# A change to a kernel

A Trainium2 kernel in raw Bass. Each change is traced through the code before it is run; then its result is given, and at the end why.

## The inputs

From the reference program:

~~~python
D_MODEL = 1024
BATCH = 1
SEQ = 512
DEPTH = 2
GRID_W = 64
CTX_LEN = 256
N_AB = (DEPTH + 1) // 2
N_C = DEPTH // 2
A_HEADS = 8
A_KV_HEADS = 2
A_HEAD_DIM = 64
A_WIDTH = A_HEADS * A_HEAD_DIM
A_KV_WIDTH = A_KV_HEADS * A_HEAD_DIM
WINDOW = 128
Q_BLOCK = WINDOW
ROPE_BASE = 10000.0
B_WIDTH = D_MODEL // 2
CONV_W = 3
AB_IN_WIDTH = 2 * A_WIDTH + 2 * A_KV_WIDTH + 4 * B_WIDTH
AB_OUT_WIDTH = A_WIDTH + B_WIDTH
C_HEADS = 8
C_KEY_DIM = 128
C_VAL_DIM = D_MODEL // C_HEADS
C_F_WIDTH = C_HEADS * C_KEY_DIM
C_I_WIDTH = C_HEADS * C_VAL_DIM
C_IN_WIDTH = 3 * C_F_WIDTH + 2 * C_I_WIDTH
CHUNK = 32
DEEPNORM_ALPHA = (2 * DEPTH) ** 0.25
DEEPNORM_BETA = (8 * DEPTH) ** -0.25
LN_EPS = 1e-5
RMS_EPS = 1e-6
HEAD_DIM = 64
N_ATTN_HEADS = 8
N_KV_GROUPS = 2
GQA_RATIO = N_ATTN_HEADS // N_KV_GROUPS
ATTN_WIDTH = N_ATTN_HEADS * HEAD_DIM
N_MLP_GROUPS = 8
MLP_WIDTH = N_MLP_GROUPS * HEAD_DIM
MIX_WIDTH = ATTN_WIDTH + MLP_WIDTH
KV_WIDTH = N_KV_GROUPS * HEAD_DIM
N_BRANCH = 3
def setup_inputs(seed=0):
    out = dict(first_inputs(seed))
    for name, value in second_inputs(seed + 1).items():
        if name != "x":
            out[name + "_2"] = value
    return out
def setup_inputs(seed=0):
    import zlib
    import numpy as np
    out = dict(_drawn_inputs(seed))
    spreads = {}
    factors = {'ctx': 4.593,
     'sink_ab': 64.0,
     'gnorm_c': 8.0,
     'cmp_b1_2': 3.194,
     'gmlp_ln_g_2': 4.847,
     'gmlp_ln_b_2': 24.143,
     'conv_b_2': 2.672,
     'ple_norm_g_2': 7.341,
     'cmp_b2_2': 2.941}
    for name, (base, spread) in spreads.items():
        noise = np.random.default_rng([zlib.crc32(name.encode()), seed]).standard_normal(out[name].shape)
        drawn = base * np.exp(spread * noise) if base else spread * noise
        out[name] = __import__('jax').numpy.asarray(drawn.astype(out[name].dtype))
    for name, factor in factors.items():
        out[name] = (out[name] * factor).astype(out[name].dtype)
    return out
~~~

## The kernel

This version passes the check below. Parts that the changes do not touch are left out, as marked.

~~~python
import numpy as np
from contextlib import ExitStack
import concourse.bass as bass
from concourse import mybir
P = 128
D = 1024
L = 512
LC = 256
T = L + LC
KT = D // P
HD = 64
NH = 8
# ... lines 13 to 16 left out
FF = 2816
FT = FF // P
NCMP = 31
UNIT = 2048
# ... lines 21 to 61 left out
class Sems:
    def __init__(self, nc, es, tag):
# ... lines 64 to 70 left out
        self.pe_tile = sem("pe_tile")
        self.act_out = sem("act_out")
        self.dve_out = sem("dve_out")
# ... lines 74 to 88 left out
        self.weights = sem("weights")
# ... lines 90 to 123 left out
        self.sigmoid = sem("sigmoid")
        self.kept = sem("kept")
        self.joined = sem("joined")
# ... lines 127 to 129 left out
def program(nc, d):
    f32, f32r, bf16 = mybir.dt.float32, mybir.dt.float32r, mybir.dt.bfloat16
    A = mybir.ActivationFunctionType
    O = mybir.AluOpType
    AX = mybir.AxisListType.X
    es = ExitStack()
    with es:
# ... lines 137 to 144 left out
        psb = es.enter_context(nc.psum_tensor("ps", [P, 8 * 512], f32))
        X = xb_[:, :].rearrange("p (k t) -> p k t", k=KT)
        PS = psb[:, :].rearrange("p (b n) -> p b n", b=8)
# ... lines 148 to 268 left out
        def stage_start():
# ... lines 270 to 281 left out
            with nc.Block() as block:
                @block.sync
                def _(sp):
# ... lines 285 to 295 left out
                    for i, ks in enumerate(chunks):
                        sp.dma_start(X[:, ks, 0:L], d["xT"][:, ks, :]).then_inc(x_arrived[i], 16)
                        sp.dma_start(X[:, ks, L:T], d["ctxT"][:, ks, :]).then_inc(x_arrived[i], 16)
# ... lines 299 to 355 left out
                    def link(ins):
                        steps[0] += 1
                        ins.then_inc(S.dve_step, 1)
                        dve.wait_ge(S.dve_step, steps[0])
# ... lines 360 to 458 left out
                    def link(ins):
                        steps[0] += 1
                        ins.then_inc(S.dve_step, 1)
                        dve.wait_ge(S.dve_step, steps[0])
# ... lines 463 to 506 left out
        def stage_ab_attention():
# ... lines 508 to 519 left out
            for n in range(NQ):
                loc = list(range(max(0, n - 1), min(NB - 1, n + 1) + 1)) if n < NB else []
                for rp in range(2):
                    G = 2 * n + rp
# ... lines 524 to 532 left out
            def region(u):
                G, part, cs, ks = units[u]
# ... lines 535 to 544 left out
            with nc.Block() as block:
# ... lines 546 to 549 left out
                def _(pe):
                    def scores(u):
                        G, part, cs, ks = units[u]
# ... lines 553 to 572 left out
                    def flip(u):
                        G, part, cs, ks = units[u]
# ... lines 575 to 582 left out
                    def mix(u):
                        G, part, cs, ks = units[u]
# ... lines 585 to 613 left out
                def _(act):
                    def exps(u):
                        G, part, cs, ks = units[u]
# ... lines 617 to 628 left out
                    def joint(G):
                        act.wait_ge(S.decays, G + 1)
                        nc.scalar.activation(parts(joint_w, G), parts(joint_w, G), A.Exp).then_inc(S.weights, 1)
                    def copy(u):
                        G, part, cs, ks = units[u]
# ... lines 634 to 659 left out
                def _(dve):
                    steps = [0]
                    def link(ins):
                        steps[0] += 1
                        ins.then_inc(S.dve_step, 1)
                        dve.wait_ge(S.dve_step, steps[0])
                    def shift(u):
                        G, part, cs, ks = units[u]
# ... lines 668 to 685 left out
                    def coefficients(G):
                        dve.wait_ge(S.probs, last_of[G] + 1)
                        dve.wait_ge(S.weights, G + 1)
# ... lines 689 to 695 left out
                    def norm(u):
                        G, part, cs, ks = units[u]
# ... lines 698 to 704 left out
                    def out(u):
                        G, part, cs, ks = units[u]
# ... lines 707 to 728 left out
        def stage_mid():
# ... lines 730 to 739 left out
            rstd, padded_, picks_ = c(T), c(KT * 32), c(2)
# ... lines 741 to 750 left out
            with nc.Block() as block:
                @block.sync
                def _(sp):
# ... lines 754 to 757 left out
                    def weights(n):
# ... lines 759 to 811 left out
                def _(pe):
# ... lines 813 to 845 left out
                    def mean(who):
                        if who:
                            pe.wait_ge(S.joined, 1)
# ... lines 849 to 952 left out
                def _(dve):
                    steps = [0]
                    def link(ins):
                        steps[0] += 1
                        ins.then_inc(S.dve_step, 1)
                        dve.wait_ge(S.dve_step, steps[0])
                    def join(i):
                        who, k = i // KT, i % KT
                        dve.wait_ge(S.pe_tile, i + 1)
                        x = X[:, k, spans[who]]
                        nc.vector.scalar_tensor_tensor(x, bank(i), modv(0, 2, who, k), x, O.mult, O.add)\
                            .then_inc(S.dve_out, 1)
# ... lines 965 to 978 left out
                    def norm(who, k):
                        x = X[:, k, spans[who]]
                        nc.vector.tensor_tensor(x, x, rstd[:, spans[who]], O.mult).then_inc(S.normed, 1)
# ... lines 982 to 1028 left out
                    nc.vector.tensor_tensor(total[:, 0:LC], total[:, 0:LC], X[:, 7, L:T], O.add).then_inc(S.joined, 1)
# ... lines 1030 to 1050 left out
        def stage_out1():
# ... lines 1052 to 1055 left out
            with nc.Block() as block:
# ... lines 1057 to 1085 left out
                def _(dve):
                    tiles_in.on_dve(dve)
                    for i in range(KT):
# ... lines 1089 to 1092 left out
                        nc.vector.scalar_tensor_tensor(X[:, i, 0:L], PS[:, 2 * (i % 4), :], modv(1, 2, 0, i),
                                                       X[:, i, 0:L], O.mult, O.add).then_inc(S.dve_out, 1)
        def stage_layer_norm(l, W, sq, tmp, start=None):
# ... lines 1096 to 1099 left out
            with nc.Block() as block:
# ... lines 1101 to 1119 left out
                def _(act):
                    for k in range(KT):
                        act.wait_ge(S.dve_out, k + 1)
                        nc.scalar.activation(sq[:, k, 0:W], X[:, k, 0:W], A.Square).then_inc(S.squares, 1)
# ... lines 1124 to 1180 left out
        def stage_c():
# ... lines 1182 to 1195 left out
            with nc.Block() as block:
# ... lines 1197 to 1205 left out
                def _(dve):
                    steps = [0]
                    def link(ins):
                        steps[0] += 1
                        ins.then_inc(S.dve_step, 1)
                        dve.wait_ge(S.dve_step, steps[0])
# ... lines 1212 to 1223 left out
                    def decays(t, dr):
# ... lines 1225 to 1227 left out
                        if t:
                            dve.wait_ge(S.keys, u - 1)
                            dve.wait_ge(S.weights, u - 1)
# ... lines 1231 to 1263 left out
                    def keys(h):
                        for lev in range(LEV):
# ... lines 1266 to 1273 left out
                            last = nc.vector.tensor_tensor(yr, br[:, :, 0:1].to_broadcast([P, n, B]), kr, O.subtract)
                        last.then_inc(S.levels_y, 1)
                    def states(h):
                        if h:
                            dve.wait_ge(S.chunk_out, NB * h)
                        dve.wait_ge(S.weights, 2 * h + 2)
# ... lines 1280 to 1293 left out
                    def weigh(h):
# ... lines 1295 to 1303 left out
                        nc.vector.tensor_tensor(zv_, zv_, q.unsqueeze(1).to_broadcast([P, LEV, L]), O.mult)\
                            .then_inc(S.levelled, 1)
                    def masks(h, n):
# ... lines 1307 to 1317 left out
                        nc.vector.copy_predicated(am[i % 2].rearrange("p (b c) -> p b c", b=4),
                                                  block_mask.bitcast(mybir.dt.uint32).rearrange("p (b c) -> p b c", b=4),
                                                  near_sum.unsqueeze(1).to_broadcast([P, 4, 32])).then_inc(S.summed, 1)
                    def scale(h):
# ... lines 1322 to 1324 left out
                        nc.vector.tensor_tensor(scaled_o.rearrange("p (n c) -> p n c", n=NB),
                                                PS[:, 7, :].rearrange("p (n c) -> p n c", n=NB),
                                                ssq[:, 2, h, :].unsqueeze(2).to_broadcast([P, NB, P]), O.mult)\
# ... lines 1328 to 1354 left out
                def _(act):
                    steps = [0]
                    def link(ins):
                        steps[0] += 1
                        ins.then_inc(S.act_step, 1)
                        act.wait_ge(S.act_step, steps[0])
# ... lines 1361 to 1398 left out
                    def decay_weights(h):
                        if h:
                            act.wait_ge(S.chunk_out, NB * h)
                        for dr in range(2):
                            act.wait_ge(S.exponents, 2 * h + dr + 1)
                            nc.scalar.activation(buf_eb[dr], buf_b[dr][:, 0:L], A.Exp).then_inc(S.weights, 1)
# ... lines 1405 to 1454 left out
                def _(pe):
# ... lines 1456 to 1479 left out
                    def flip_keys(h):
# ... lines 1481 to 1484 left out
                        for dr in range(2):
                            pe.wait_ge(S.state_keys, 2 * h + dr + 1)
                            for i, a in enumerate([L, L + P] + [b * P for b in order(dr)[0:2]]):
# ... lines 1488 to 1597 left out
        rstd = c(2 * L).rearrange("p (g t) -> p g t", g=2)
        cg = c(NCG)
        fbuf_at = c.at
        fbuf = c(KT * L).rearrange("p (k t) -> p k t", k=KT)
# ... lines 1602 to 1624 left out
        hid = c(FT * L).rearrange("p (j t) -> p j t", j=FT)
# ... lines 1626 to 1696 left out
        def layer2(layer):
            layer_now[0] = layer
            base = NU2 * layer
            xt = [X[:, k, 0:L] for k in range(KT)]
            def stage_front():
# ... lines 1702 to 1717 left out
                rms = rstd[:, 0, :]
                jobs = [("kvc", "D"), ("q0", "D"), ("q1", "D"), ("ksw", "D"), ("rot_q0", "D"), ("zv0", "A"),
# ... lines 1720 to 1722 left out
                at = {name: i for i, (name, _) in enumerate(jobs)}
# ... lines 1724 to 1730 left out
                def emptied(name):
                    who = jobs[at[name]][1]
                    return who, sum(w == who for _, w in jobs[:at[name] + 1])
                def both(v):
                    return v.unsqueeze(1).to_broadcast([P, 2, L])
                with nc.Block() as block:
# ... lines 1737 to 1754 left out
                    def _(pe):
                        def begin(name):
                            i = at[name]
                            if i >= 3:
                                who, n = emptied(jobs[i - 3][0])
# ... lines 1760 to 1799 left out
                        def rotate(name, tiles, n):
                            begin(name)
                            for s, x in enumerate(tiles):
# ... lines 1803 to 1897 left out
                        for n in range(NB):
                            m = constb("cmp")[:, n * 32:(n + 1) * 32].unsqueeze(1).to_broadcast([P, 8, 32])
# ... lines 1900 to 1904 left out
                        pe.wait_ge(S.weights, 1)
# ... lines 1906 to 1911 left out
                    def _(act):
# ... lines 1913 to 1917 left out
                        def finished(name):
                            act.wait_ge(S.pe_tile, at[name] + 1)
# ... lines 1920 to 1924 left out
                        for k in range(KT):
                            if k % 2 == 0:
                                nc.scalar.activation(squares_of[:, k:k + 2, :], X[:, k:k + 2, 0:L], A.Square)\
# ... lines 1928 to 1939 left out
                        for b in range(2):
                            finished(f"zv{b}")
# ... lines 1942 to 1950 left out
                        finished("gate")
# ... lines 1952 to 1958 left out
                        finished("fold")
# ... lines 1960 to 1964 left out
                        for i in range(NB):
                            last = nc.scalar.activation(gates[:, i, :], pair("fold")[:, 1, 24 * i:24 * i + 24],
                                                        A.Sigmoid, scale=rtok[:, i:i + 1])
# ... lines 1968 to 1976 left out
                        nc.scalar.activation(ef, ef, A.Exp).then_inc(S.weights, 1)
                        finished("vt")
# ... lines 1979 to 1982 left out
                        finished("turn")
# ... lines 1984 to 1986 left out
                    def _(dve):
                        steps = [0]
                        def link(ins):
                            steps[0] += 1
                            ins.then_inc(S.dve_step, 1)
                            dve.wait_ge(S.dve_step, steps[0])
                        def low(n):
                            stream2.split_low(dve, base + n)
                        def finished(name):
                            dve.wait_ge(S.pe_tile, at[name] + 1)
                        def scaled(name, dst):
                            finished(name)
                            nc.vector.tensor_tensor(dst, pair(name), both(rms), O.mult).then_inc(S.dve_out, 1)
                        def turn_by(name, x, cos, sin):
                            finished(name)
# ... lines 2002 to 2017 left out
                        nc.vector.tensor_tensor(wsT, wsT, const2("tri").unsqueeze(1).to_broadcast([P, NH, P]), O.mult)
# ... lines 2019 to 2026 left out
                        for a in range(2):
                            for g in range(2):
                                src = kvc[:, g, 16 * a:16 * a + 16 * NCMP].rearrange("p (n b) -> p b n", b=16)
                                last = nc.vector.tensor_tensor(
                                    blk4[:, 16 * a:16 * a + 16, g, 0:NCMP], src,
                                    pe_[:, 16 * a:16 * a + 16].unsqueeze(2).to_broadcast([P, 16, NCMP]), O.add)
# ... lines 2033 to 2063 left out
                        link(nc.vector.tensor_tensor(zv, zv, row("ln_g").unsqueeze(1).to_broadcast([P, NB, L]), O.mult))
# ... lines 2065 to 2069 left out
                        finished("w2")
                        dve.wait_ge(S.ready, 3)
                        for r in range(4):
                            rs = slice(32 * r, 32 * r + 32)
                            last = nc.vector.tensor_tensor(
                                vblk[rs, :, r * HD:(r + 1) * HD],
                                pair("w2")[rs, 1, 0:P].rearrange("p (g e) -> p g e", g=2),
                                row("b2v")[rs, :].unsqueeze(1).to_broadcast([32, 2, HD]), O.add)
                        last.then_inc(S.dve_out, 1)
                        finished("rot_c")
                        nc.vector.tensor_tensor(tmp[:, 0, 0:64], pair("rot_c")[:, 0, 0:64], const2("sinc"), O.mult)
                        link(nc.vector.tensor_tensor(kcT, kcT, const2("cosc"), O.mult))
                        for g in range(2):
                            hs, ks = slice(HD * g, HD * g + HD), slice(32 * g, 32 * g + 32)
                            last = nc.vector.tensor_tensor(kcB[hs, ks], kcT[hs, ks], tmp[hs, 0, ks], O.add)
                        last.then_inc(S.dve_out, 1)
                        def mlp(b):
                            name = f"mlp{b}"
                            finished(name)
                            js = slice(2 * b, 2 * b + 2)
                            bias = row("bs").rearrange("p (j t) -> p j t", j=NT4)
                            for j in (2 * b, 2 * b + 1):
                                last = nc.vector.tensor_tensor(
                                    vm[:, j, :].rearrange("p (c t) -> p c t", c=NB),
                                    pair(name)[:, j % 2, :].rearrange("p (c t) -> p c t", c=NB),
                                    bias[:, j, :].unsqueeze(1).to_broadcast([P, NB, P]), O.add)
# ... lines 2096 to 2101 left out
                        finished("cmp")
# ... lines 2103 to 2106 left out
                        nc.vector.scalar_tensor_tensor(ex, sc, ASCALE, st[:, 1, :].unsqueeze(2).to_broadcast([P, 32, 32]),
                                                       O.mult, O.add).then_inc(S.dve_out, 1)
                        dve.wait_ge(S.weights, 1)
# ... lines 2110 to 2116 left out
                        nc.vector.tensor_tensor(ex, ex, st[:, 3, :].unsqueeze(2).to_broadcast([P, 32, 32]), O.mult)\
                            .then_inc(S.probs, 1)
            def stage_attention():
# ... lines 2120 to 2139 left out
                with nc.Block() as block:
# ... lines 2141 to 2156 left out
                    def _(pe):
                        def scores(u):
# ... lines 2159 to 2162 left out
                            for c_, (r, s) in enumerate(combos):
# ... lines 2164 to 2166 left out
                            for g in range(2):
                                last = nc.tensor.matmul(
                                    r_[:, g, :].rearrange("p (c t) -> p c t", c=nc_)[:, :, n * P:w], constb("ident"),
                                    constb("up").unsqueeze(1).to_broadcast([P, nc_, P]), start=False, stop=True)
# ... lines 2171 to 2181 left out
                        def mix(u):
                            n, combos, nc_, w = shape(u)
                            pe.wait_ge(S.copied, 2 * u + 2)
                            for c_, (r, s) in enumerate(combos):
# ... lines 2186 to 2254 left out
                        def link(ins):
                            steps[0] += 1
                            ins.then_inc(S.dve_step, 1)
                            dve.wait_ge(S.dve_step, steps[0])
# ... lines 2259 to 2307 left out
            def stage_tail():
                S, N = stage_sems()
                u_wo, u_up, u_dn, u_p = [base + U2[n] for n in ("wo", "up", "down", "pleg")]
# ... lines 2311 to 2313 left out
                pT = hid[:, 8:10, :]
                pp = hid[:, 10:18, :]
                hs = fbuf[:, 0:4, :].rearrange("p (b s) t -> p b s t", b=2)
                hc = fbuf[:, 4:8, :].rearrange("p (b s) t -> p b s t", b=2)
                chunks = [range(0, 8), range(8, 16), range(16, FT)]
                res_gain = {"wo": "post_mix", "dn": "post_ffn"}
# ... lines 2320 to 2326 stand in the diff
                sum_bank = {"attn": 4, "mlp": 5, "wo0": 0, "wo1": 1, "up0": 2, "up1": 3, "dn0": 2, "dn1": 2, "ple": 3}
                pooled = {"attn": 0, "mlp": 0, "wo0": 3, "wo1": 5, "up0": 8, "up1": 11, "dn0": 14, "dn1": 16, "ple": 22}
# ... lines 2329 to 2334 stand in the diff
                    return PS[:, b, :].rearrange("p (h t) -> p h t", h=2)
                def half_bank(s, m):
                    return two(2 + 2 * s + m)
                def wo_banks(m, s=None):
                    if s is None:
                        return tile2(4 * m), tile2(4 * m + 2)
                    return two(4 * s + 2 * (m - 2)), two(4 * s + 2 * (m - 2) + 1)
                with nc.Block() as block:
                    @block.sync
                    def _(sp):
                        sp.sem_clear(N.range)
                        if layer == 0:
                            loads = small_loads(sp, S, 1)
                        stream2.load(sp, base + 16, u_dn + 8)
# ... lines 2349 to 2355 stand in the diff
                        if layer == 0:
                            sp.wait_ge(S.load, loads)
                    @block.gpsimd
                    def _(pool):
                        done = [0]
                        def add(k, ts):
# ... lines 2362 to 2384 left out
                    def _(pe):
                        def tile(u, h, out, ts, ks, first=True, last=True, ready=None, free=False):
                            wh, wl = [x.rearrange("p (k n) -> p k n", k=KT) for x in (high(u), low(u))]
                            hs_ = slice(h * P, (h + 1) * P)
                            for k in ks:
                                if ready is not None:
                                    pe.wait_ge(S.operand, ready + k % KT + 1)
                                ins = product3(out, wh[:, k % KT, hs_], wl[:, k % KT, hs_], ah[k % KT][:, ts],
                                               al[k % KT][:, ts], first and k == ks[0], last and k == ks[-1])
                                if free and k < ks[-1]:
# ... lines 2395 to 2403 left out
                        def project_out(u):
                            def unit(m, h, s=None):
                                ts = slice(0, L) if s is None else halves[s]
                                for i, bank in enumerate(wo_banks(m, s)):
# ... lines 2408 to 2415 left out
                            for s in range(2):
                                for m in (2, 3):
                                    stream2.ready(pe, u + m)
                                    pe.wait_ge(S.joined, s + 1)
# ... lines 2420 to 2423 left out
                        def project_down_end(u):
                            ks = chunks[2]
                            ready = SPLIT_DN + 16
                            for m in range(2):
                                stream2.ready(pe, u + m)
                                for h in range(2):
                                    last = tile(u + m, h, PS[:, 2 * m + h, :], slice(0, L), ks, False, True,
                                                ready if m + h == 0 else None)
                                last.then_inc(S.pe_tile, 1)
                            for s in range(2):
                                for m in (2, 3):
# ... lines 2435 to 2437 left out
                                    for h in range(2):
                                        last = tile(u + m, h, half_bank(s, m)[:, h, :], halves[s], ks)
# ... lines 2440 to 2445 left out
                        for s in range(2):
                            for j in range(2):
                                stream2.ready(pe, u_up + j)
                                if s == 0:
                                    pe.wait_ge(S.joined, 5 + j)
                                for h in range(2):
                                    last = tile(u_up + j, h, PS[:, PAIR[j] + h, halves[s]], halves[s], range(KT),
# ... lines 2453 to 2458 left out
                        for j in range(2, FT):
# ... lines 2460 to 2466 left out
                            for h in range(2):
                                last = tile(u_up + j, h, PS[:, PAIR[j % 4] + h, :], slice(0, L), range(KT),
                                            free=(j == FT - 1 and h == 1))
# ... lines 2470 to 2476 left out
                                for h in range(2):
                                    last = tile(u, h, PS[:, 2 * m + h, :], slice(0, L), chunks[v], v == 0, v == 1 and m >= 2,
                                                SPLIT_DN + KT * v if m + h == 0 else None, m == 3 and h == 1)
                                last.then_inc(S.pe_tile, 1)
                        project_down_end(u_dn + 8)
                        w = raw(u_p).rearrange("p (k n) -> p k n", k=2)
# ... lines 2483 to 2495 stand in the diff
                            stream2.ready(pe, u_g + m)
                            if m < 3:
                                pe.wait_ge(S.kept, (4, 6, 8)[m])
                            if m == 3:
                                pe.wait_ge(S.res_root, sum_no["ple"])
# ... lines 2501 to 2507 stand in the diff
                    def _(act):
                        evicts = [0]
                        def finished(name):
                            act.wait_ge(S.pe_tile, job_no[name])
                        def split(n, name):
                            if name:
                                finished(name)
                            stream2.split_high(act, n)
                        def copy(m, ts, bank):
                            evicts[0] += 1
                            nc.scalar.activation(fbuf[:, 2 * m:2 * m + 2, ts], bank, A.Copy).then_inc(S.act_out, 1)
                        def square(m, ts):
                            nc.scalar.activation(sq[:, 2 * m:2 * m + 2, ts], fbuf[:, 2 * m:2 * m + 2, ts], A.Square)\
                                .then_inc(S.squares, 1)
                        def empty(name, m):
                            finished(name)
                            copy(m, slice(0, L), tile2(2 * m))
                            act.wait_ge(S.act_out, evicts[0])
                            square(m, slice(0, L))
                        def joined(n, m, s=None):
                            act.wait_ge(S.joined, n)
                            square(m, slice(0, L) if s is None else halves[s])
                        def root(name, g, ts, n=D):
                            act.wait_ge(S.sums, sum_no[name])
                            nc.scalar.activation(rstd[:, g, ts], PS[:, sum_bank[name], ts], A.Sqrt,
                                                 bias=const("eps")[:, 1:2], scale=1.0 / n).then_inc(S.res_root, 1)
                        def operand(name, s, k):
                            act.wait_ge(S.res_next, (2 * KT if name == "dn" else 0) + KT * s + k + 1)
                            nc.scalar.activation(ah[k][:, halves[s]], X[:, k, halves[s]], A.Copy,
                                                 scale=vec2(next_gain[name], k)).then_inc(S.rms_high, 1)
                        def next_squares(s):
                            for k in range(0, KT, 2):
                                nc.scalar.activation(sq[:, k:k + 2, halves[s]], X[:, k:k + 2, halves[s]], A.Square)\
                                    .then_inc(S.res_squares, 1)
                        def chunk(v):
                            act.wait_ge(S.ready, chunks[v][-1] + 1)
                            for k in chunks[v]:
                                if k % KT < KT - 1:
                                    act.wait_ge(S.mixed, 7 * v + k % KT + 1)
                                else:
                                    finished(("up21", "dn3", "dn7")[v])
                                nc.scalar.activation(ah[k % KT], hid[:, k, :], A.Copy).then_inc(S.rms_high, 1)
                        split(u_wo + 1, None)
                        for i, name in enumerate(("attn", "mlp")):
                            root(name, i, slice(0, L), L)
                        split(u_wo + 2, "wo0")
                        joined(1, 0)
                        split(u_wo + 3, "wo1")
                        joined(2, 1)
                        joined(3, 2, 0)
                        joined(4, 3, 0)
                        root("wo0", 0, halves[0])
                        for k in range(2):
                            operand("wo", 0, k)
                        split(u_up, "wo2B")
                        joined(5, 2, 1)
                        for k in range(2, KT):
                            operand("wo", 0, k)
                        joined(6, 3, 1)
                        split(u_up + 1, "wo3B")
                        next_squares(0)
                        root("wo1", 0, halves[1])
                        for k in range(KT):
                            operand("wo", 1, k)
                        next_squares(1)
# ... lines 2573 to 2575 left out
                        for j in range(FT):
                            if j == FT - 1:
                                chunk(0)
                            if j:
                                split(u_up + j + 2, jobs[up_done[j] - 1])
# ... lines 2581 to 2591 left out
                        for i in range(1, 8):
                            split(u_dn + i + 1, f"dn{i - 1}")
# ... lines 2594 to 2596 left out
                        for m in (2, 3):
                            copy(m, slice(0, L), tile2(2 * m))
# ... lines 2599 to 2602 left out
                        joined(7, 2, 0)
                        joined(8, 3, 0)
                        root("dn0", 0, halves[0])
                        for k in range(2):
                            operand("dn", 0, k)
                        split(u_g, "dn10B")
# ... lines 2609 to 2636 stand in the diff
                        def link(ins):
                            steps[0] += 1
                            ins.then_inc(S.dve_step, 1)
                            dve.wait_ge(S.dve_step, steps[0])
                        def finished(name):
                            dve.wait_ge(S.pe_tile, job_no[name])
                        def inverse(name, g, ts):
                            dve.wait_ge(S.res_root, sum_no[name])
                            nc.vector.reciprocal(rstd[:, g, ts], rstd[:, g, ts]).then_inc(S.rms_root, 1)
                            dve.wait_ge(S.rms_root, sum_no[name])
                        def result(name, s, k):
                            if k == 0:
                                inverse(f"{name}{s}", 0, halves[s])
                            nc.vector.scalar_tensor_tensor(fbuf[:, k, halves[s]], fbuf[:, k, halves[s]],
                                                           vec2(res_gain[name], k), rstd[:, 0, halves[s]], O.mult, O.mult)\
                                .then_inc(S.res_scaled, 1)
                        def add(name, s, k):
                            dve.wait_ge(S.res_scaled, (2 * KT if name == "dn" else 0) + KT * s + k + 1)
                            x = X[:, k, halves[s]]
                            nc.vector.tensor_tensor(x, x, fbuf[:, k, halves[s]], O.add).then_inc(S.res_next, 1)
                        def operand(name, s, k):
                            first = SPLIT_UP if name == "wo" else SPLIT_G
                            dve.wait_ge(S.rms_high, first + KT * s + k + 1)
                            nc.vector.scalar_tensor_tensor(al[k][:, halves[s]], X[:, k, halves[s]],
                                                           vec2(next_gain[name], k), ah[k][:, halves[s]].bitcast(f32),
                                                           O.mult, O.subtract).then_inc(S.operand, 1)
                        def join(m, s):
                            finished(f"dn{8 + m}{'AB'[s]}")
                            v = fbuf[:, 2 * m:2 * m + 2, halves[s]]
                            nc.vector.tensor_tensor(v, v, half_bank(s, m), O.add).then_inc(S.joined, 1)
                        def meet(name, m, s=None):
                            finished(name)
                            ts = slice(0, L) if s is None else halves[s]
                            v, w = fbuf[:, 2 * m:2 * m + 2, ts], sq[:, 2 * m:2 * m + 2, ts]
                            for i, (out, bank) in enumerate(zip((v, w), wo_banks(m, s))):
                                r = rstd[:, i, ts]
                                last = nc.vector.tensor_tensor(out, bank, r.unsqueeze(1).to_broadcast([P, 2, r.shape[1]]),
                                                               O.mult)
                            link(last)
                            nc.vector.tensor_tensor(v, v, w, O.add).then_inc(S.joined, 1)
                        def half(name, s, weights):
                            for k in range(KT + 2):
# ... lines 2679 to 2681 left out
                                    add(name, s, k - 1)
                                if k >= 2:
                                    operand(name, s, k - 2)
                                if k == 3 and weights:
                                    split_low(dve, weights)
                                    if name == "dn":
# ... lines 2688 to 2698 stand in the diff
                                nc.vector.tensor_tensor(al[k % KT], hid[:, k, :], ah[k % KT].bitcast(f32), O.subtract)\
                                    .then_inc(S.operand, 1)
                        split_low(dve, u_wo + 1)
                        inverse("attn", 0, slice(0, L))
                        inverse("mlp", 1, slice(0, L))
                        meet("wo0", 0)
                        split_low(dve, u_wo + 2)
                        split_low(dve, u_wo + 3)
                        meet("wo1", 1)
                        meet("wo2A", 2, 0)
                        meet("wo3A", 3, 0)
                        half("wo", 0, u_up)
                        split_low(dve, u_up + 1)
                        half("wo", 1, None)
                        split_low(dve, u_up + 2)
                        def scaled(j):
# ... lines 2715 to 2718 left out
                            nc.vector.tensor_tensor(hs[:, j % 2, :, :], tile2(PAIR[j % 4]),
                                                    rstd[:, 1, :].unsqueeze(1).to_broadcast([P, 2, L]), O.mult)\
# ... lines 2721 to 2725 left out
                        for j in range(FT):
                            if j == FT - 1:
# ... lines 2728 to 2732 left out
                            if 0 < j < FT - 1:
# ... lines 2734 to 2744 left out
                        gated(FT - 1)
# ... lines 2746 to 2748 left out
                                chunk(i // 4 + 1)
                        for m in range(9, 12):
                            split_low(dve, u_dn + m)
                        dve.wait_ge(S.act_out, 2)
                        join(2, 0)
                        join(3, 0)
# ... lines 2755 to 2773 stand in the diff
        stage_layer_norm(1, L, sq, fbuf[:, 0, :], first_loads)
        for layer in range(2):
            layer2(layer)
        S, N = stage_sems()
        with nc.Block() as block:
            @block.sync
            def _(sp):
                sp.dma_start(d["out"], X[:, :, 0:L]).then_inc(S.store, 16)
                sp.wait_ge(S.store, 16)
HEAD_COLUMNS = np.concatenate([np.arange(HD) + HD * h for t in range(NT4) for h in (t, t + 4)])
# ... lines 2784 to 2854 left out
def layout(i):
# ... lines 2856 to 2869 left out
    wo = f["w_out_ab"][0]
    ab_out = np.concatenate([wo[0:512][HEAD_COLUMNS], wo[512:]], axis=0)
# ... lines 2872 to 2880 left out
    for l in range(2):
        g = {k[:-2]: v[l] for k, v in f.items() if k.endswith("_2")}
        w = g["w_in"]
        q, kc, vc, ks, vs, kw, vw, zg, zu, zv = np.split(
            w, np.cumsum([512, 128, 128, 128, 128, 128, 128, 24, 512]), axis=1)
        win = np.concatenate([q[:, HEAD_COLUMNS], kc[:, :64], vc[:, :64], kc[:, 64:], vc[:, 64:], ks, kw, vs, vw,
                              zu, zv], axis=1)
        c1 = g["cmp_w1"].reshape(2, 4, 8, HD, 256).transpose(1, 0, 3, 2, 4).reshape(4, P, UNIT)
        wo = np.concatenate([g["w_o"][0:512][HEAD_COLUMNS], g["w_o"][512:]], axis=0)
        up = g["w_up"].reshape(D, 2, FT, P).transpose(0, 2, 1, 3).reshape(D, -1)
        dn = np.concatenate([g["w_down"], np.zeros((24 * P - FF, D), np.float32)])
        dn = dn.reshape(3, 8, P, 4, 256).transpose(0, 3, 2, 1, 4).reshape(12, P, UNIT)
        pj = ktiles(g["w_ple_proj"]).reshape(1, P, UNIT)
        seg.append(np.concatenate([units_of(win), c1, units_of(wo), units_of(up), dn, units_of(g["w_ple_gate"]), pj]))
        a = np.zeros((P, NV2), np.float32)
        for name, x in [("pre_mix", vec(g["pre_mix_g"])), ("b1", vec(g["cmp_b1"].reshape(-1))),
# ... lines 2897 to 2900 left out
                        ("cw", g["conv_w"].reshape(3, 2, FT, P).transpose(3, 2, 1, 0).reshape(P, -1)),
                        ("cb", g["conv_b"].reshape(2, FT, P).transpose(2, 1, 0).reshape(P, -1)),
# ... lines 2903 to 2933 left out
~~~

## The check

Each version is built for the chip and then run in the instruction-level simulator with its race detector on. The run must end, and the outputs must be finite and agree with the reference within bounds. A version can fail by a data race, a semaphore race, a deadlock, NaN or inf, wrong values, a read of memory that it has not written, or a refusal by the build. The simulator fills memory that was never written with NaN and refuses most reads of bytes that still belong to an earlier tile.

## Change 1, to the kernel above

~~~diff
--- before.py
+++ after.py
@@ -2320,7 +2320,7 @@
                 next_gain = {"wo": "pre_ffn", "dn": "ple_g"}
                 jobs = ["wo0", "wo1", "wo2A", "wo3A", "wo2B", "wo3B", "up0A", "up1A", "up0B", "up1B"]
                 jobs += [f"up{j}" for j in range(2, FT)] + [f"dn{i}" for i in range(10)]
-                jobs += ["dn10A", "dn11A", "dn10B", "dn11B"] + [f"p{j}" for j in range(KT)] + [f"g{m}" for m in range(4)]
+                jobs += ["dn10A", "dn11A", "dn10B", "dn11B"] + [f"p{j}" for j in range(KT)] + [f"g{m}" for m in range(3)] + ["g3a", "g3b"]
                 job_no = {name: i + 1 for i, name in enumerate(jobs)}
                 up_done = [job_no[f"up{j}B" if j < 2 else f"up{j}"] for j in range(FT)]
                 sum_no = {"attn": 1, "mlp": 2, "wo0": 3, "wo1": 4, "up0": 5, "up1": 6, "dn0": 7, "dn1": 8, "ple": 9}
@@ -2329,6 +2329,7 @@
                 PAIR = [4, 6, 0, 2]
                 P_BANK = [0, 1, 4, 5, 6, 7, 0, 1]
                 SPLIT_UP, SPLIT_DN, SPLIT_G = 0, 2 * KT, 2 * KT + FT
+                gate_parts = [(m, slice(2 * m, 2 * m + 2)) for m in range(3)] + [(3, slice(6, 7)), (3, slice(7, 8))]
                 def tile2(b):
                     return PS[:, b:b + 2, :]
                 def two(b):
@@ -2349,7 +2350,7 @@
                         sp.wait_ge(S.operand, SPLIT_DN + 16)
                         sp.dma_start(pT, d["pT"][layer, :, :].rearrange("p (k t) -> p k t", k=2)).then_inc(S.load2, 16)
                         stream2.load(sp, u_dn + 8, u_g + 1)
-                        sp.wait_ge(S.kept, KT)
+                        sp.wait_ge(S.pe_tile, job_no["p7"])
                         stream2.fetch(sp, u_g + 1)
                         stream2.load(sp, u_g + 2, u_g + 6)
                         sp.wait_ge(S.load2, 16)
@@ -2483,13 +2484,15 @@
                         stream2.arrived(pe, u_p)
                         pe.wait_ge(S.load2, 16)
                         for j in range(KT):
+                            if j in (4, 5):
+                                pe.wait_ge(S.joined, j + 5)
                             if j >= 6:
                                 pe.wait_ge(S.kept, j - 5)
                             for k in range(2):
                                 last = nc.tensor.matmul(PS[:, P_BANK[j], :], w[:, k, j * P:(j + 1) * P], pT[:, k, :],
                                                         start=(k == 0), stop=(k == 1))
                             last.then_inc(S.pe_tile, 1)
-                            if j == 3:
+                            if j == 5:
                                 pe.wait_ge(S.res_root, sum_no["dn0"])
                                 sums("dn1", halves[1], sq)
                         for m in range(4):
@@ -2501,7 +2504,8 @@
                             for h in range(2):
                                 last = tile(u_g + m, h, PS[:, PAIR[m] + h, :], slice(0, L), range(KT),
                                             ready=SPLIT_G + KT if m + h == 0 else None)
-                            last.then_inc(S.pe_tile, 1)
+                                if m == 3 or h == 1:
+                                    last.then_inc(S.pe_tile, 1)
                             if m == 0:
                                 sums("ple", slice(0, L), sq)
                     @block.scalar
@@ -2609,28 +2613,28 @@
                         joined(9, 2, 1)
                         for k in range(2, KT):
                             operand("dn", 0, k)
-                        joined(10, 3, 1)
+                            if k == 3:
+                                joined(10, 3, 1)
                         def keep(j):
                             finished(f"p{j}")
                             nc.scalar.activation(pp[:, j, :], PS[:, P_BANK[j], :], A.Copy).then_inc(S.kept, 1)
                         act.wait_ge(S.operand, SPLIT_G)
                         for j in range(4):
                             keep(j)
+                        next_squares(0)
                         root("dn1", 0, halves[1])
                         for k in range(KT):
                             if k + 4 < KT:
                                 keep(k + 4)
                             operand("dn", 1, k)
+                        next_squares(1)
                         split(u_g + 1, "dn11B")
-                        next_squares(0)
-                        next_squares(1)
                         root("ple", 1, slice(0, L))
-                        for m in range(4):
+                        for i, (m, ks) in enumerate(gate_parts):
                             if m < 3:
                                 split(u_g + m + 2, f"g{m}")
-                            act.wait_ge(S.dve_out, FT + m + 1)
-                            nc.scalar.activation(fbuf[:, 2 * m:2 * m + 2, :], fbuf[:, 2 * m:2 * m + 2, :], A.Sigmoid)\
-                                .then_inc(S.sigmoid, 1)
+                            act.wait_ge(S.dve_out, FT + i + 1)
+                            nc.scalar.activation(fbuf[:, ks, :], fbuf[:, ks, :], A.Sigmoid).then_inc(S.sigmoid, 1)
                     @block.vector
                     def _(dve):
                         steps = [0]
@@ -2688,11 +2692,10 @@
                                         join(2, 1)
                                     else:
                                         meet("wo2B", 2, 1)
-                                if k == 7 and weights:
-                                    if name == "dn":
-                                        join(3, 1)
-                                    else:
-                                        meet("wo3B", 3, 1)
+                                if k == 4 and name == "dn" and weights:
+                                    join(3, 1)
+                                if k == 7 and name == "wo" and weights:
+                                    meet("wo3B", 3, 1)
                         def chunk(v):
                             for k in chunks[v]:
                                 dve.wait_ge(S.rms_high, SPLIT_DN + k + 1)
@@ -2755,19 +2758,20 @@
                         half("dn", 0, u_g)
                         half("dn", 1, None)
                         split_low(dve, u_g + 1)
-                        for m in range(4):
-                            finished(f"g{m}")
+                        for i, (m, ks) in enumerate(gate_parts):
+                            finished(jobs[job_no["g0"] - 1 + i])
                             if m == 0:
                                 inverse("ple", 1, slice(0, L))
-                            pg = fbuf[:, 2 * m:2 * m + 2, :]
-                            nc.vector.tensor_tensor(pg, tile2(PAIR[m]),
-                                                    rstd[:, 1, :].unsqueeze(1).to_broadcast([P, 2, L]), O.mult)\
+                            pg, n = fbuf[:, ks, :], ks.stop - ks.start
+                            b = PAIR[m] + ks.start - 2 * m
+                            nc.vector.tensor_tensor(pg, PS[:, b:b + n, :],
+                                                    rstd[:, 1, :].unsqueeze(1).to_broadcast([P, n, L]), O.mult)\
                                 .then_inc(S.dve_out, 1)
                             if m < 3:
                                 split_low(dve, u_g + m + 2)
-                            dve.wait_ge(S.sigmoid, m + 1)
-                            link(nc.vector.tensor_tensor(pg, pg, pp[:, 2 * m:2 * m + 2, :], O.mult))
-                            nc.vector.tensor_tensor(X[:, 2 * m:2 * m + 2, 0:L], X[:, 2 * m:2 * m + 2, 0:L], pg, O.add)
+                            dve.wait_ge(S.sigmoid, i + 1)
+                            link(nc.vector.tensor_tensor(pg, pg, pp[:, ks, :], O.mult))
+                            nc.vector.tensor_tensor(X[:, ks, 0:L], X[:, ks, 0:L], pg, O.add)
             stage_front()
             stage_attention()
             stage_tail()
~~~

### Trace

1. Hunks in diff order.
 - `jobs`: `g3` becomes `g3a`, `g3b` (pe_tile numbering).
 - `gate_parts`: five parts, k slices 0:2, 2:4, 4:6, 6:7, 7:8.
 - Sync: `S.kept >= KT` becomes `S.pe_tile >= job_no["p7"]` before `fetch(sp, u_g + 1)`.
 - PE, p loop: waits on `S.joined` at j = 4, 5; the `sums("dn1", ...)` moves from after j = 3 to after j = 5 (banks 6, 7, 2).
 - PE, gate loop: an increment after each half of m = 3.
 - Scalar: `joined(10, 3, 1)` moves to after operand k = 3; `next_squares(0)` before `root("dn1")`; `next_squares(1)` before `split(u_g + 1)`; sigmoids run by part.
 - Vector: `join(3, 1)` at k = 4 instead of 7; the gate loop runs by part (fbuf, PS, pp, X, dve_out, sigmoid).

2. Job numbers. Ten wo/up names, 20 `up2..up21` (FT = 22) reach 30, dn0..dn9 reach 40, dn10A..dn11B 41 to 44, p0..p7 45 to 52, g0 53, g1 54, g2 55, g3a 56, g3b 57. PE emits the gates with `if m == 3 or h == 1`: m = 0, 1, 2 give one increment each and m = 3 gives two, so 57 in all. On the vector side `jobs[job_no["g0"] - 1 + i]` is jobs[52..56], that is g0, g1, g2, g3a, g3b. Scalar still asks only for `g0`..`g2`, which exist. The numbering closes.

3. PSUM banks of the p loop. `half_bank(s, m)` is `two(2 + 2 * s + m)`: dn10A bank 4, dn11A bank 5, dn10B bank 6, dn11B bank 7. `P_BANK = [0, 1, 4, 5, 6, 7, 0, 1]`. Earlier, p4 and p5 came behind `sums("dn1")`, which stands on the squares taken after `joined(10)`. Does the move let p4 overwrite bank 6 before `join(2, 1)` has read it? The joins count in order: 7 = (2,0), 8 = (3,0), 9 = (2,1), 10 = (3,1). PE waits `j + 5`: 9 before p4 (bank 6), 10 before p5 (bank 7). Each increment rides on the reading instruction itself. These waits close it. p2 and p3 in banks 4 and 5 are not altered: `S.res_root` for dn0 could only be met after j = 3 if `sums("dn0")` was issued earlier, and its waits are in lines left out.

4. Bank 2. `sums("dn1")` shares it with dn0's sum, and `pe.wait_ge(S.res_root, sum_no["dn0"])` moved with it. p6 still needs `kept` 1 (bank 0), p7 `kept` 2 (bank 1).

5. Can the new order of waits form a cycle? PE at p4 needs joined 9. Vector in `half("dn", 0, u_g)` reaches `join(2, 1)` at k = 3, after `operand(1)`, which needs scalar's operand k = 1; scalar issues k = 0, 1 right after `root("dn0")`, which needs nothing from p4. For joined 10, vector at k = 4 has done `add(3)` and `operand(2)`, which needs scalar's operand k = 2. Scalar's operand 2 follows `joined(9, 2, 1)`, given at vector's k = 3. Scalar then issues operand 3 (res_next from `add(3)`, at vector's k = 4) and waits for joined 10, which vector gives at the end of k = 4. Vector at k = 5 wants rms_high of operand 3, already issued. No cycle. For `half("dn", 1, None)` weights is None, so no join repeats; for wo, `meet("wo3B", 3, 1)` stays at k = 7.

6. Scalar later: keep(0..3) need p0..p3. `root("dn1")` needs the sums issued after p5, and p4 and p5 need only joined 9 and 10, given earlier. keep(4), keep(5) need p4, p5; keep(6) needs p6, which needs `kept` 1. It progresses.

7. `next_squares(0)` early: does it write sq while someone reads it? It writes `sq[:, k:k + 2, halves[0]]`. dn0's sum over that half has finished, since scalar passed `root("dn0")`. The pending dn1 squares and sums use `halves[1]`. It reads X half 0, finished because scalar's own operand("dn", 0, 7) waited `res_next` 2·KT + 8. `next_squares(1)` writes half 1 after `root("dn1")`, so those sums are complete, and X half 1 is awaited by operand("dn", 1, k). The res_squares increments keep their order, 4 for half 0, then 4 for half 1. The Pool consumer's lines are left out; its counts stay 14, 16, 22.

8. The earlier square by `joined(10, 3, 1)`: sq[6:8, halves[1]] and fbuf[6:8, halves[1]]. The squares order is unchanged (9, then 10). Vector's `join(3, 1)` waits `finished("dn11B")` and touches half 1 while `result` touches half 0. No overlap.

9. Sync's wait: does `pe_tile >= 52` protect what `kept >= 8` protected? The unit read from `raw(u_p)` is used only by the p matmuls; 52 comes with p7's last matmul, and the Trainium skill's TensorE page states that MATMULs start and complete in program order. Reads of `raw(u_g)` by splits are also behind it: p7 follows `kept` 2 (after scalar's `split(u_g)`) and joined 9 (after vector's `split_low` at k = 3). The ring mapping is left out, but the raw readers printed are all covered. pp and banks 0 to 7 are not written by this load.

10. Gate phase banks. m = 0 writes 4, 5 with kept 4; m = 1 writes 6, 7 with kept 6; m = 2 writes 0, 1 with kept 8; m = 3 writes 2, 3 after `res_root` of ple. Part 3 gives `b = 2 + 6 - 6 = 2`, part 4 `b = 2 + 7 - 6 = 3`, matching `PAIR[m] + h`. Vector may read bank 2 after g3a while PE writes bank 3. The Trainium skill's PSUM page puts a collision on one bank and quadrant; these are different banks, so the overlap is legal.

11. Gate counters. dve_out stands at FT after `scaled`; parts give FT + 1 .. FT + 5, and scalar waits FT + i + 1. Sigmoid reaches 5, vector waits i + 1. The slices are [P, 1, 512] for the last two on every operand: fbuf[6:7], PS[2:3], rstd broadcast to [P, 1, L], pp[6:7], X[6:7]. One PSUM input per vector instruction. `m < 3` keeps the splits u_g+2..u_g+4 once each, since parts 3 and 4 have m = 3. `inverse("ple")` runs once, at i = 0.

12. Final X adds: X is read by next_squares on scalar before `root("ple")`, and vector's sigmoid wait lies behind that on scalar's FIFO queue. RAW on pg is covered by `link`.

13. Weighing: the riskiest new access is p4/p5 writing banks 6 and 7 before the dn1 sums; `pe.wait_ge(S.joined, j + 5)` closes it. The early `next_squares(0)` comes second, closed by `root("dn0")` before it. No fault is found in the printed lines; what remains is the left-out Pool and stream code. The forecast is a pass.

Verdict before the run: it passes the check (chance of passing: 88 in 100).

### Result

The version passed the check. It also gave the right result on a Trainium2 chip.

## Why change 1 passed

A near version failed with a data race:

~~~text
PsumBankConflict: PSUM bank conflict (core 0): DVE READ(ps) and the earlier PE WRITE(ps) both use PSUM bank 6, partitions 0-31, and nothing orders them: the earlier instruction is PE instruction #8926 and engine DVE is only synchronized with PE instructions through #8880.
Prior Instruction I-14417 :  PE Matmult out=[dt.float32@ps_set+3072:[[4096, 128], [1, 512]]] in=[dt.float32@arena2_set+13248:[[23019, 128], [1, 512]], dt.float32@raw_ring_set+3584:[[4096, 128], [1, 128]]] start_tensor_calc=False stop_tensor_calc=True tile_size=(128, 128) tile_position=(0, 0)  update:S[pe_tile_a]++1
[cut]
~~~

From that version to this one:

~~~diff
--- before.py
+++ after.py
@@ -2485,4 +2485,6 @@
                         pe.wait_ge(S.load2, 16)
                         for j in range(KT):
+                            if j in (4, 5):
+                                pe.wait_ge(S.joined, j + 5)
                             if j >= 6:
                                 pe.wait_ge(S.kept, j - 5)
@@ -2612,5 +2614,6 @@
                         for k in range(2, KT):
                             operand("dn", 0, k)
-                        joined(10, 3, 1)
+                            if k == 3:
+                                joined(10, 3, 1)
                         def keep(j):
                             finished(f"p{j}")
@@ -2690,9 +2693,8 @@
                                     else:
                                         meet("wo2B", 2, 1)
-                                if k == 7 and weights:
-                                    if name == "dn":
-                                        join(3, 1)
-                                    else:
-                                        meet("wo3B", 3, 1)
+                                if k == 4 and name == "dn" and weights:
+                                    join(3, 1)
+                                if k == 7 and name == "wo" and weights:
+                                    meet("wo3B", 3, 1)
                         def chunk(v):
                             for k in chunks[v]:
~~~

The riskiest place is p4 and p5 on PE. `P_BANK = [0, 1, 4, 5, 6, 7, 0, 1]` puts them in banks 6 and 7, where `half_bank(s, m)` (`two(2 + 2 * s + m)`) keeps dn10B and dn11B until `join(2, 1)` and `join(3, 1)` read them. In the passing kernel `sums("dn1", halves[1], sq)` stood after j = 3, and its squares follow `joined(10, 3, 1)`. So p4 came behind both joins, if the unprinted body of `sums` waits for those squares. Change 1 moves the sum behind j = 5; `pe.wait_ge(S.joined, j + 5)` restores the order, with joined 9 for p4 and 10 for p5.

The near version lacks that wait. Its message names a PE write at `ps_set+3072`: 3072 / 512 = 6, bank 6. The weight offset `raw_ring_set+3584` is 2048 + 1024 + 4 * 128, so j = 4, k = 1, the last matmul of p4. The DVE read is likely `join(2, 1)`; the message does not name its line. DVE was synchronized with PE only through #8880, and the write was #8926.

The rule is in the message: two engines on one bank and partitions need an order. The skill's PSUM page agrees.

The trace in hindsight. The forecast was right. Step 3 decided it: it asked whether p4 could overwrite bank 6 before `join(2, 1)`, and closed that with joined 9 and 10, the order the near version lacked. Recounted: p0 to p7 are jobs 45 to 52 and the gates 53 to 57. Step 3 rests on the left-out body of `sums`, step 5 on where the sum for dn0 is issued, step 7 on the Pool code, step 9 on the ring mapping and step 11 on the left-out increment of `scaled`. The simulator pass and the right result on the chip settle these doubts for the version as run.

To carry over. When a matmul group or a sum moves to another place on the PE queue, list which PSUM banks the instructions it used to hold back will write, and find for each bank the wait that its last reader's increment satisfies.
